# A change to a kernel

A Trainium2 kernel in raw Bass. Each change is traced through the code before it is run; then its result is given, and at the end why.

## The inputs

From the reference program:

~~~python
D_MODEL = 2048
BATCH = 1
SEQ = 256
DEPTH = 2
PLE_DIM = 256
N_EVEN = (DEPTH + 1) // 2
N_ODD = DEPTH // 2
CHUNK = 64
CONV_W = 4
EPS = 1e-6
A_DK = 128
A_WIDTH = D_MODEL // 2
A_HEADS = A_WIDTH // A_DK
A_DV = A_WIDTH // A_HEADS
A_QK = A_HEADS * A_DK
B_WIDTH = D_MODEL // 2
B_BLOCK = 128
B_BLOCKS = B_WIDTH // B_BLOCK
LRU_C = 8.0
C_DK = 128
C_DV = 256
C_WIDTH = D_MODEL
C_HEADS = C_WIDTH // C_DV
C_QK = C_HEADS * C_DK
EVEN_IN = 2 * A_QK + 2 * A_WIDTH + 2 * B_WIDTH
EVEN_MIX = A_WIDTH + B_WIDTH
ODD_IN = 2 * C_QK + 3 * C_WIDTH + 2 * C_HEADS
ODD_MIX = C_WIDTH
N_EVEN_2 = (DEPTH + 1) // 2
N_ODD_2 = DEPTH // 2
N_MEM = 256
ROPE_THETA = 500000.0
ROT_FRAC = 4
Q_BLOCK = 128
MLA_HEADS = 8
MLA_Q_RANK = 512
MLA_KV_RANK = 256
MLA_NOPE = 128
MLA_ROPE = 64
MLA_V = 128
MOBA_HEADS = 8
MOBA_DH = 128
MOBA_BLOCK = 256
MOBA_TOPK = 3
MOBA_QCHUNK = 32
SWA_HEADS = 16
SWA_KV_HEADS = 2
SWA_DH = 64
SWA_WINDOW = 128
DIL_HEADS = 6
DIL_DH = 128
MEM_HEADS = 4
MEM_DH = 128
def setup_inputs(seed=0):
    out = dict(first_inputs(seed))
    for name, value in second_inputs(seed + 1).items():
        if name != "x":
            out[name + "_2"] = value
    return out
def setup_inputs(seed=0):
    import zlib
    import numpy as np
    out = dict(_drawn_inputs(seed))
    spreads = {}
    factors = {'e_norm': 4.604,
     'a_lb_logits': 8.0,
     'a_norm': 7.356,
     'b_conv_b': 3.951,
     'b_b_r': 8.0,
     'b_b_i': 8.0,
     'o_norm': 5.548,
     'c_conv_b': 8.0,
     'c_b_i': 8.0,
     'c_norm': 8.0,
     'ple_norm': 4.487,
     'ev_norm_g_2': 8.0,
     'ev_q_norm_g_2': 8.0,
     'ev_kv_norm_g_2': 8.0,
     'ev_mem_norm_g_2': 8.0,
     'od_norm_g_2': 8.0,
     'od_sinks_2': 48.776,
     'od_mem_norm_g_2': 8.0,
     'final_norm_g_2': 7.852}
    for name, (base, spread) in spreads.items():
        noise = np.random.default_rng([zlib.crc32(name.encode()), seed]).standard_normal(out[name].shape)
        drawn = base * np.exp(spread * noise) if base else spread * noise
        out[name] = __import__('jax').numpy.asarray(drawn.astype(out[name].dtype))
    for name, factor in factors.items():
        out[name] = (out[name] * factor).astype(out[name].dtype)
    return out
~~~

## The kernel

This version passes the check below. Parts that the changes do not touch are left out, as marked.

~~~python
import numpy as np
T = 256
P = 128
D = 2048
KD = D // P
EPS = 1e-6
SLOTS = 4
RAW_SLOTS = 8
CELLS_MAX = 4
PACKED = P // 2
NEG = -1.0e30
def stage_table():
# ... lines 13 to 52 left out
def unit_cells(blocks, nb):
    n = 2 if blocks < 16 else 8 if blocks == 16 else 10
    small, more = divmod(blocks, n)
# ... lines 56 to 77 left out
        self.name, self.x, self.blocks, self.pairs, self.nb = row[:5]
# ... lines 79 to 131 left out
def build(nc, A, out):
# ... lines 133 to 138 left out
    ADD, SUB, MUL, MAX = ALU.add, ALU.subtract, ALU.mult, ALU.max
# ... lines 140 to 142 left out
    with ctx:
        def sb(name, shape, dt=F32):
            return ctx.enter_context(nc.sbuf_tensor(name, shape, dt))
        def sem(name):
            return ctx.enter_context(nc.semaphore(name))
        with nc.sbuf_tensor("oa", [P, 32, T], F32) as oa:
            pass
        xa = sb("xa", [P, 16, 2 * T], F32R)
        with nc.sbuf_tensor("ob", [P, 40, T], F32) as ob:
            pass
        xb = sb("xb", [P, 20, 2 * T], F32R)
        with nc.sbuf_tensor("os", [P, 12, T], F32) as os:
# ... lines 155 to 162 left out
        tb = sb("tb", [P, 2, T])
# ... lines 164 to 172 left out
        small = sb("small", [P, 64])
# ... lines 174 to 181 left out
        ps = ctx.enter_context(nc.psum_tensor("ps", [P, 8, 512], F32))
# ... lines 183 to 187 left out
        def spare(bank):
            return ps[:, bank, :].rearrange("p (a b) -> p a b", b=T)
        sq_next, sq_second = spare(4), spare(5)
        def level_sums(g):
            return ob[:, 8:14, :].rearrange("p a b -> p (a b)") if g == 0 else (
# ... lines 193 to 199 left out
        def wide(ap, n):
            return ap.unsqueeze(2).to_broadcast([P, n, T])
        def along(ap, n):
            return ap.unsqueeze(1).to_broadcast([P, n, T])
        x_loaded = [sem(f"x_loaded{i}") for i in range(8)]
        gain_loaded, ident_loaded = sem("gain_loaded"), sem("ident_loaded")
        cols_loaded, consts_loaded = sem("cols_loaded"), sem("consts_loaded")
        unit_loaded = [sem(f"unit_loaded{i}") for i in range(RAW_SLOTS)]
        act_rounded, unit_used = sem("act_rounded"), sem("unit_used")
        lo_pool, lo_dve = sem("lo_pool"), sem("lo_dve")
        pair_out = sem("pair_out")
        x_ready = sem("x_ready")
        sq_ready, sq_added, sums_ready = sem("sq_ready"), sem("sq_added"), sem("sums_ready")
        sq_folded = sem("sq_folded")
        var_ready, std_ready = sem("var_ready"), sem("std_ready")
        rs_ready, turned_ready, rst_ready = sem("rs_ready"), sem("turned_ready"), sem("rst_ready")
        dve_step, act_step = sem("dve_step"), sem("act_step")
        ones_set = sem("ones_set")
        stream_loaded = [sem("stream_loaded0"), sem("stream_loaded1")]
# ... lines 219 to 227 stand in the diff
        lr_conv, lr_w, lr_pre, lr_act, lr_x = (
            sem("lr_conv"), sem("lr_w"), sem("lr_pre"), sem("lr_act"), sem("lr_x"))
        lr_th, lr_a, lr_sq, lr_fix, lr_root, lr_u = (
            sem("lr_th"), sem("lr_a"), sem("lr_sq"), sem("lr_fix"), sem("lr_root"), sem("lr_u"))
        y_gate, y_done = sem("y_gate"), sem("y_done")
        g_sig = sem("g_sig")
        gained, new_h, hi_ready, gate_sum, gate_sig, h_gained = (
            sem("gained"), sem("new_h"), sem("hi_ready"), sem("gate_sum"), sem("gate_sig"), sem("h_gained"))
        cv_pre, cv_sig, cv_done = sem("cv_pre"), sem("cv_sig"), sem("cv_done")
        mg_split = sem("mg_split")
        mg_in, mg_exp, mg_lf, mg_g, mg_gcols, mg_max = (
            sem("mg_in"), sem("mg_exp"), sem("mg_lf"), sem("mg_g"), sem("mg_gcols"), sem("mg_max"))
        ml_s, ml_mask, ml_e, ml_p, ml_o, ml_h, ml_sums, ml_var, ml_std = (
            sem("ml_s"), sem("ml_mask"), sem("ml_e"), sem("ml_p"), sem("ml_o"), sem("ml_h"),
            sem("ml_sums"), sem("ml_var"), sem("ml_std"))
        ml_sq, ml_sq_sum, ml_den = sem("ml_sq"), sem("ml_sq_sum"), sem("ml_den")
        rope_loaded, kpe_ready = sem("rope_loaded"), sem("kpe_ready")
        at_s, at_neg, at_e, at_p, at_turned, at_pt, at_o, at_done = (
            sem("at_s"), sem("at_neg"), sem("at_e"), sem("at_p"), sem("at_turned"), sem("at_pt"), sem("at_o"),
            sem("at_done"))
# ... lines 248 to 254 left out
        for name, squares, additions in (("x", 8, 7), ("ple0", 8, 7), ("h1", 8, 7), ("mem", 8, 7), ("ple1", 8, 7),
                                         ("first", 16, 14), ("cq", 2, 1), ("ckv", 1, 0), ("x3", 8, 7), ("last", 8, 6)):
# ... lines 257 to 261 left out
        ZX_AT, ZX_END, n = {}, {}, 0
        for slot in range(18):
# ... lines 264 to 278 left out
        class Steps:
            def __init__(self, eng, s):
                self.eng, self.s, self.n = eng, s, 0
            def post(self, ins):
                self.n = self.n + 1
                ins.then_inc(self.s, 1)
            def wait(self):
                self.eng.wait_ge(self.s, self.n)
            def __call__(self, ins):
                self.post(ins)
                self.wait()
# ... lines 290 to 331 left out
        def wait_lo(eng, st, p, q, back=0):
# ... lines 333 to 338 left out
            last = st.pairs - 1
# ... lines 340 to 343 left out
            eng.wait_ge(lo_dve if mine else lo_pool, (p + before) * each + (count - last * each))
        block = ctx.enter_context(nc.Block())
        @block.sync
        def _(sp):
            def load(st):
                wd = A["w_" + st.name]
                def pair(p, par, units=None):
                    for q in units or range(st.upp):
                        at = sum(st.sizes[:q])
                        slot, _, n, unit, _ = unit_of(st, p, par, q)
# ... lines 354 to 358 left out
                        sp.dma_start(raw[:, slot, 0:n], src[:, at:at + n]).then_inc(unit_loaded[slot], 16)
# ... lines 360 to 391 left out
        def _(pool):
            def split(st):
                def pair(p, par, units=None):
                    for q in units or range(st.upp):
                        if (not isinstance(p, int) or p >= st.lo_from) and q in st.lo_dve:
                            continue
                        at, slot, n, unit, _ = unit_of(st, p, par, q)
# ... lines 399 to 420 left out
                def sigmoid_zb(c):
                    zb = ob[:, 32 + 2 * c:34 + 2 * c, :]
                    pool.wait_ge(z_sig, 2 + c // 2)
                    nc.gpsimd.tensor_tensor(zb, zb, ob[:, 28 + 2 * c:30 + 2 * c, :] if c < 2 else
                                            ob[:, 12 + 2 * c:14 + 2 * c, :], MUL).then_inc(z_pool, 1)
# ... lines 426 to 438 left out
        def _(pe):
            mm = nc.tensor.matmul
            def product(st, p, par, new=None, units=None):
# ... lines 442 to 457 left out
                for q in units:
                    cells, slot = st.cells(p, q), unit_of(st, p, par, q)[1]
# ... lines 460 to 508 left out
            def sums(name):
                acc, half = square_sums(name)
# ... lines 511 to 513 left out
                mm(ps[:, 7, half * T:half * T + T], ones[:, :], acc[:, 0, :], start=True, stop=True).then_inc(sums_ready, 1)
# ... lines 515 to 530 left out
            def lru_gates(n):
# ... lines 532 to 538 left out
                for j in range(2):
                    wt = (gs, pt)[j][:, :, :, :].rearrange("p a b c -> p (a b c)")
                    ins = mm(ps[:, 4 + n % 4, j * T:(j + 1) * T], wt[:, n * P:(n + 1) * P], ob[:, n, :],
# ... lines 542 to 555 left out
            def head_sums(c):
                pe.wait_ge(hn_gate, c + 1)
                if c >= 2:
                    pe.wait_ge(hn_mix, c + 1)
                for j in range(2):
                    ins = mm(ps[:, HN_BANK[c], j * T:(j + 1) * T], ones[:, :], w[:, 8 + 2 * c + j, :],
                             start=True, stop=True)
                ins.then_inc(hn_sums, 1)
            for g in range(2):
                for level in range(9):
                    n = 9 * g + level
# ... lines 567 to 577 stand in the diff
                        if level < 8:
                            for tt in range(2):
                                c, size, half = hd * T + tt * P, 2 ** level, P // 2
                                bank, at = 4 + c // 512, c % 512
                                if level == 0:
                                    ins = mm(ps[:, bank, at:at + P], k_[:, hd, tt * P:(tt + 1) * P],
                                             q_[:, hd, tt * P:(tt + 1) * P], start=True, stop=True)
                                elif level == 7:
                                    ins = mm(ps[0:half, bank, at + half:at + P], k_[:, hd, tt * P:tt * P + half],
                                             q_[:, hd, tt * P + half:(tt + 1) * P], start=True, stop=True)
                                else:
                                    for side in range(2):
                                        here = slice(side * half, (side + 1) * half)
                                        to = ps[here, bank, at + side * half:at + (side + 1) * half]
                                        queries = q_[:, hd, tt * P + side * half:tt * P + (side + 1) * half]
                                        to, queries = (ap.rearrange("p (n s) -> p n s", s=size)[:, :, size // 2:size]
                                                       for ap in (to, queries))
                                        ins = mm(to, k_[:, hd, tt * P + side * half:tt * P + (side + 1) * half], queries,
                                                 start=True, stop=True)
                                        if (hd, tt, side) == (3, 1, 0):
                                            ins.then_inc(hg_lv_out, 1)
                        else:
                            ins = mm(ps[:, 4, hd * P:(hd + 1) * P], k_[:, hd, 0:P], q_[:, hd, P:T],
                                     start=True, stop=True)
                    ins.then_inc(hg_lv_out, 1 if 1 <= level <= 6 else 2)
                    if n == 17:
                        head_sums(0)
                    for k, (p, q) in enumerate(ZX_AT[n]):
                        product(zx, p, p % 2, units=(q,))
                        if n == 17 and k == 0:
                            pe.wait_ge(hg_masked, 18)
                            head_sums(1)
                pe.wait_ge(hg_masked, 9 * g + 9)
# ... lines 611 to 662 left out
            def ml_scores(hd):
# ... lines 664 to 668 left out
                mm(ps[:, 5, :], rows_of[:, hd:hd + 1].to_broadcast([P, P]), gm_parts, start=True, stop=True).then_inc(ml_s, 1)
# ... lines 670 to 738 left out
            def attend(couples, gate, a, values_ready, memory_ready=None):
                def chunk(c):
                    p, first, last = gate_chunk(couples, c)
# ... lines 742 to 744 left out
                for c, heads in enumerate(couples):
# ... lines 746 to 748 left out
                    else:
                        p, _, last = gate_chunk(couples, c)
# ... lines 751 to 784 left out
            for b in range(2):
                pe.wait_ge(sq_ready, NORMS["last"][2] + b)
# ... lines 787 to 789 left out
        def _(act):
# ... lines 791 to 800 left out
            def rounded(st, p, q, par=None):
                at, slot, n, unit, loads = unit_of(st, p, par, q)
# ... lines 803 to 805 left out
                if st.packed:
                    af(packed_halves(slot)[0], raw[:, at, 0:n].rearrange("p (c n) -> p c n", n=PACKED),
                       ACT.Copy).then_inc(act_rounded, 1)
                    return
                af(w_hi[:, slot, 0:n], raw[:, at, 0:n], ACT.Copy).then_inc(act_rounded, 1)
# ... lines 811 to 849 left out
            def round_h(name, update, j, par, gain):
# ... lines 851 to 858 left out
                if gain is None:
                    af(x[:, ds(j * 2, 2), 0:T], hp, ACT.Copy).then_inc(hi_ready, 1)
                else:
                    for b in range(2):
                        ins = af(x[:, ds(j * 2 + b, 1), 0:T], hp[:, b:b + 1, :], ACT.Copy,
                                 scale=cols[:, ds(j * 2 + (COL_AT[gain] + b), 1)])
# ... lines 865 to 867 left out
            def gain_stream(name, j, par, src, gain):
                if not (isinstance(j, int) and j < 2):
                    act.wait_ge(x_ready, j + (XR[name] - 1))
                for b in range(2):
                    ins = af(spare(5 - par)[:, b, :], src[:, b, :], ACT.Copy,
                             scale=cols[:, ds(j * 2 + (COL_AT[gain] + b), 1)])
# ... lines 874 to 885 left out
            def x_norm(k):
                j = k - 7
                if 0 <= j < 8:
                    if j > 2:
                        act.wait_ge(sq_added, j - 2)
                    af(spare(6 + j % 2) if j else sq_sum, h[:, 2 * j:2 * j + 2, :], ACT.Square).then_inc(sq_ready, 1)
# ... lines 892 to 899 left out
            def lru_sigmoids(n):
# ... lines 901 to 904 left out
                af(ob[:, 8 + n, :], pre[:, 0:T], ACT.Sigmoid, bias=col("b_b_r", 1, n)).then_inc(lr_act, 1)
                af(pre[:, T:2 * T], pre[:, T:2 * T], ACT.Sigmoid, bias=col("b_b_i", 1, n)).then_inc(lr_act, 1)
            def ein_behind(p, par, q):
                if (p, q) == (2, 2):
                    root("x", RS_LAYER)
                if (p, q) == (3, 1):
                    act.wait_ge(par_in, 1)
                    af(small[:, 0:24], small[:, 0:24], ACT.Exp).then_inc(par_exp, 1)
# ... lines 913 to 915 left out
                if p == 9:
                    r = ob[:, 8 + q, :]
# ... lines 918 to 921 left out
                    af(ps[:, 4 + q // 2, q % 2 * T:(q % 2 + 1) * T], r, ACT.Tanh,
                       scale=small[:, 40 + q:41 + q]).then_inc(lr_th, 1)
                    act.wait_ge(lr_th, q + 1)
                    af(r, r, ACT.Exp, scale=small[:, 48 + q:49 + q]).then_inc(lr_a, 1)
                if p == 10:
                    c = q % 4
                    if q < 4:
                        act.wait_ge(lr_a, 2 * c + 2)
                        af(ob[:, 24 + 2 * c:26 + 2 * c, :], ob[:, 8 + 2 * c:10 + 2 * c, :], ACT.Square).then_inc(lr_sq, 1)
                    else:
                        act.wait_ge(lr_fix, c + 1)
                        af(ps[:, 4 + c, :], ps[:, 4 + c, :], ACT.Sqrt).then_inc(lr_root, 1)
                if p == 11 and q < 4:
                    act.wait_ge(lr_u, q + 1)
                    act.wait_ge(pair_out, STORED["ein"] + 8)
# ... lines 937 to 946 stand in the diff
                    act.wait_ge(pair_out, STORED["ein"] + 9 + c)
# ... lines 948 to 963 stand in the diff
                act.wait_ge(hg_o, g + 1)
                for k in range(2):
                    af(w[:, 8 + 4 * g + 2 * k:10 + 4 * g + 2 * k, :], spare(6 + k), ACT.Square).then_inc(hn_gate, 1)
            def y_high(src, c, k):
                af(xb[:, 2 * k:2 * k + 2, 0:T], src, ACT.Copy).then_inc(y_hi, 1)
            def head_roots(c):
                r = w[:, 8 + 2 * c:10 + 2 * c, :]
                act.wait_ge(hn_sums, c + 1)
                step(af(r, spare(HN_BANK[c]), ACT.Abs_reciprocal_sqrt, bias=small[:, 56:57], scale=1.0 / P))
                af(roots_squared(c), r, ACT.Square).then_inc(hn_std, 1)
            def keep_ple0(p):
                st = ST["ple0"]
                act.wait_ge(unit_used, st.unit0 + (p + 1) * st.upp)
                act.wait_ge(pair_out, st.pair0 + p)
                af(ob[:, 2 * p + 24:2 * p + 26, :], one_bank(st, p), ACT.Copy).then_inc(pair_out, 1)
            def ple_unit(p):
                rounded(ple0, p, 0)
            for slot in range(18):
# ... lines 982 to 989 stand in the diff
                        act.wait_ge(z_dve, 1)
                        af(ob[:, 16:20, :], ob[:, 36:40, :], ACT.Sigmoid).then_inc(z_sig, 1)
                        y_high(w[:, 32:34, :], 0, 0)
# ... lines 993 to 999 stand in the diff
                        y_high(w[:, 34:36, :], 1, 1)
                if slot == 4:
                    act.wait_ge(pair_out, STORED["einz"] + 2)
                    af(ob[:, 16:20, :], w[:, 24:28, :], ACT.Sigmoid).then_inc(z_sig, 1)
                if slot == 10:
                    act.wait_ge(pair_out, STORED["einz"] + 4)
                    af(ob[:, 28:32, :], ob[:, 32:36, :], ACT.Sigmoid).then_inc(z_sig, 1)
            act.wait_ge(pair_out, STORED["einz"] + 7)
            act.wait_ge(z_pool, 3)
            af(ob[:, 28:30, :], w[:, 28:30, :], ACT.Sigmoid).then_inc(z_sig, 1)
# ... lines 1010 to 1017 left out
            af(ob[:, 30:32, :], w[:, 30:32, :], ACT.Sigmoid).then_inc(z_sig, 1)
# ... lines 1019 to 1023 left out
            y_high(spare(HN_BANK[0]), 0, 4)
# ... lines 1025 to 1050 left out
            def keep_ple(p):
# ... lines 1052 to 1055 left out
                af(pl_of(1, p), one_bank(st, p), ACT.Copy).then_inc(pair_out, 1)
# ... lines 1057 to 1095 left out
            def gate_sigmoid(sg, p, par):
                act.wait_ge(gate_sum, p + (GS[sg.name] + 1))
                a = ps[:, banks(sg, par), 0:T]
                af(a, a, ACT.Sigmoid).then_inc(gate_sig, 1)
# ... lines 1100 to 1112 left out
            def conv_sigmoid(p, par):
# ... lines 1114 to 1116 left out
                af(sm[:, par, :, :], spare(4 + par), ACT.Sigmoid).then_inc(cv_sig, 1)
            def mg_behind(p, par, q):
                if p == 0 and q == 4:
                    conv_sigmoid(7, 1)
                if p == 0 and q == 10:
                    act.wait_ge(mg_in, 1)
                    af(w[:, 36, :], w[:, 36, :], ACT.Exp, scale=-1.0).then_inc(mg_exp, 1)
# ... lines 1124 to 1135 left out
                if p == 1 and q == 13:
                    act.wait_ge(mg_g, 2)
                    af(small[:, 0:16], ps[:, 7, 0:16], ACT.Copy).then_inc(mg_gcols, 1)
# ... lines 1139 to 1147 left out
            def head_gates(hd):
# ... lines 1149 to 1152 left out
                af(w[:, 36:38, :], oa[:, 4 * hd:4 * hd + 2, :], ACT.Sigmoid).then_inc(y_gate, 1)
# ... lines 1154 to 1156 left out
            for hd in range(8):
                gates_chunk(3 * hd)
                act.wait_ge(ml_mask, hd + 1)
                for kt in range(2):
                    af(sm[:, 0, kt, kt * P:T], sm[:, 0, kt, kt * P:T], ACT.Exp, scale=-1.0,
                       bias=small[:, 8 * kt + hd:8 * kt + hd + 1]).then_inc(ml_e, 1)
# ... lines 1163 to 1254 left out
            def attend(couples, gate, a, then):
                st = ST[gate]
                def chunk(c, start, end):
                    p, first, last = gate_chunk(couples, c)
# ... lines 1259 to 1268 left out
                for c, heads in enumerate(couples):
                    p, _, last = gate_chunk(couples, c)
# ... lines 1271 to 1324 left out
            def gain_last(j):
                act.wait_ge(sq_ready, j + (NORMS["last"][0] + 1))
                for b in range(2):
                    ins = af(h[:, ds(j * 2 + b, 1), :], h[:, ds(j * 2 + b, 1), :], ACT.Copy,
                             scale=cols[:, ds(j * 2 + (COL_AT["final_norm_2"] + b), 1)])
# ... lines 1330 to 1355 left out
        def _(dve):
            step = Steps(dve, dve_step)
            tt, ts, stt, cp = (nc.vector.tensor_tensor, nc.vector.tensor_scalar, nc.vector.scalar_tensor_tensor,
# ... lines 1359 to 1367 left out
            def lower(st, p, par):
# ... lines 1369 to 1371 left out
                for q in st.lo_dve:
                    at, slot, n, unit, _ = unit_of(st, p, par, q)
# ... lines 1374 to 1387 left out
            def take(st, p, par, dst, scale):
                tt(dst, sums_of(st, p, par), along(rs[:, scale, :], st.nb), MUL).then_inc(pair_out, 1)
# ... lines 1390 to 1403 left out
            def root(name, which, width):
                half = square_sums(name)[1]
                dve.wait_ge(sums_ready, ROOTS[name] + (2 if name in ("first", "cq") else 1))
                ts(ps[:, 6, 0:T], ps[:, 7, half * T:half * T + T], 1.0 / width, EPS, MUL, ADD).then_inc(var_ready, 1)
# ... lines 1408 to 1421 left out
            def lower_x(src, x, kt, count, gain=None):
                hi, lo = (x[:, ds(kt, 2), half * T:(half + 1) * T] for half in range(2))
                if gain is None:
                    tt(lo, src, hi.bitcast(F32), SUB).then_inc(x_ready, 1)
# ... lines 1426 to 1470 left out
            for j in range(1, 8):
                dve.wait_ge(sq_ready, j + 1)
                tt(sq_sum, sq_sum, spare(6 + j % 2), ADD).then_inc(sq_added, 1)
# ... lines 1474 to 1477 left out
            tt(w[:, 32:34, :], a, tb[:, :, :], ADD).then_inc(pair_out, 1)
# ... lines 1479 to 1484 left out
            def bounds_in():
# ... lines 1486 to 1489 left out
                ts(small[:, 16:24], small[:, 40:48], -1.0, None, MUL).then_inc(par_in, 1)
            def bounds_out():
# ... lines 1492 to 1500 left out
                ts(small[:, 48:56], small[:, 40:48], -1.0, None, MUL).then_inc(par_done, 1)
                step(tt(col("ev_norm"), col("ev_norm"), col("final_norm"), MUL))
            def convolve_block(n):
                xb_, xc = w[:, 32 + n, :], ob[:, n, :]
# ... lines 1505 to 1511 left out
                step.post(stt(xc[:, 3:T], xb_[:, 0:T - 3], tap(0), acc[:, 3:T], MUL, ADD))
                cp(xc[:, 0:3], acc[:, 0:3]).then_inc(lr_conv, 1)
            def turned_scale(n, at, count=2):
                dve.wait_ge(turned_ready, n)
                cp(rst[:, at:at + count], ps[:, 7, T:T + count]).then_inc(rst_ready, 1)
                dve.wait_ge(rst_ready, n)
            def values(name, p, scale, *runs):
# ... lines 1519 to 1521 left out
                for t in range(2):
                    at = 0
                    for k, (block, n) in enumerate(runs):
                        ins = ts(w[:, block:block + n, t * P:(t + 1) * P],
                                 ps[:, 2 * par + t, at * P:(at + n) * P].rearrange("p (a b) -> p a b", b=P),
                                 rst[:, scale + t:scale + t + 1], None, MUL)
                        at += n
                        if t == 0 or k < len(runs) - 1:
                            step.post(ins)
# ... lines 1531 to 1541 stand in the diff
                    take(ST["ein"], p, p % 2, w[:, at:at + 2, :], RS_LAYER)
                    dve.wait_ge(pair_out, STORED["ein"] + p + 1)
                if p == 1:
                    dve.wait_ge(pair_out, STORED["ein"] + 1)
                    step(tt(w[:, 32:34, :], w[:, 32:34, :], along(rs[:, RS_LAYER, :], 2), MUL))
                if p == 1:
                    bounds_in()
                if p == 2:
# ... lines 1550 to 1558 left out
                if p in (5, 7):
                    for n in range(2 * p - 10, 2 * p - 6):
                        dve.wait_ge(lr_act, 2 * n + 2)
                        tt(ig[:, n, :], ps[:, 4 + n % 4, T:2 * T], ob[:, n, :], MUL).then_inc(lr_x, 1)
                if p == 8:
                    dve.wait_ge(consts_loaded, 16 * 4)
                    step(cp(lvl[:, :, :].rearrange("p a b -> p (a b)"), ob[:, 36:40, :].rearrange("p a b -> p (a b)")))
                    dve.wait_ge(lr_x, 8)
                if p == 9:
                    for c in range(4):
                        dve.wait_ge(lr_th, 2 * c + 2)
                        dve.wait_ge(lr_sq, c + 1)
                        stt(spare(4 + c), ob[:, 24 + 2 * c:26 + 2 * c, :], 1.0, spare(4 + c), ADD, MUL).then_inc(lr_fix, 1)
                    for c in range(4):
                        dve.wait_ge(lr_root, c + 1)
                        u = ig[:, 2 * c:2 * c + 2, :]
                        tt(u, u, spare(4 + c), MUL).then_inc(lr_u, 1)
                if p == 10:
                    dve.wait_ge(lr_u, 4)
                    for c in range(4):
                        dve.wait_ge(hg_sig, c + 1)
                        qc = q[:, 2 * c:2 * c + 2, :]
                        tt(qc, qc, spare(4 + c), MUL).then_inc(hg_q, 1)
                    for n in range(4):
                        recur(n)
            for n in range(4, 6):
                recur(n)
            for c in range(4):
                dve.wait_ge(hg_sig, 5 + c)
# ... lines 1588 to 1638 stand in the diff
                if level < 8:
                    size = max(2 ** level, 1)
                    later = slice(size // 2, size)
                    nc.vector.copy_predicated(
                        am[:, 0:1024].rearrange("p (c n s) -> p c n s", c=8, s=size)[:, :, :, later],
                        lvl[:, level, :].rearrange("p (n s) -> p n s", s=size)[:, :, later].unsqueeze(1).to_broadcast(
                            [P, 8, P // size, size - size // 2]),
                        ps[:, 4:6, :].rearrange("p a b -> p (a b)").rearrange(
                            "p (c n s) -> p c n s", c=8, s=size)[:, :, :, later],
                    ).then_inc(hg_masked, 1)
                else:
                    cp(am[:, 1024:1536], ps[:, 4, :]).then_inc(hg_masked, 1)
                dve.wait_ge(hg_masked, n + 1)
            def gated_by(c):
                y = w[:, 32 + 2 * c:34 + 2 * c, :]
                dve.wait_ge(z_pool, 3 + c)
                tt(y, y, ob[:, 32 + 2 * c:34 + 2 * c, :], MUL).then_inc(z_dve, 1)
                dve.wait_ge(z_dve, c + 1)
            def results(slot):
                p = ZX_END.get(slot - 1)
                if p is not None:
                    buf, at = (w, 24) if p < 2 else (ob, 28) if p < 6 else (w, 16)
                    store("einz", buf, at, RS_LAYER, p, p + 1)
            def mixed(g, k):
                dve.wait_ge(hn_gate, 2 * g + k + 1)
                for j in range(2):
                    hd = 4 * g + 2 * k + j
                    ins = stt(w[:, hd, :], spare(6 + k)[:, j, :], col("a_norm", 1, hd), w[:, 24 + hd, :], MUL, MUL)
                    if j == 0:
                        step.post(ins)
                ins.then_inc(hn_mix, 1)
            def head_out(c):
                v, r, yc = spare(HN_BANK[c]), w[:, 8 + 2 * c:10 + 2 * c, :], w[:, 2 * c:2 * c + 2, :]
# ... lines 1672 to 1674 left out
                dve.wait_ge(hn_mix, c + 1)
                stt(v, v, -0.5 / P, yc, MUL, MUL).then_inc(hn_y, 1)
                dve.wait_ge(hn_y, c + 1)
            def y_low(src, k):
                dve.wait_ge(y_hi, k + 1)
                lower_x(src, xb, 2 * k, XR["y0"] + k + 1)
            def keep_ple(p):
                st = ST["ple0"]
                dve.wait_ge(unit_used, st.unit0 + (p + 1) * st.upp)
                cp(w[:, 2 * p + 16:2 * p + 18, :], one_bank(st, p)).then_inc(pair_out, 1)
            step(nc.vector.memset(small[:, 56:57], EPS))
# ... lines 1686 to 1714 stand in the diff
                    if g and level in (4, 6):
                        gated_by(level // 2 - 2)
                    masked(g, level)
                    if g and level == 5:
                        y_low(w[:, 32:34, :], 0)
                    if g and level == 8:
                        y_low(w[:, 34:36, :], 1)
                    if level != 7:
# ... lines 1723 to 1730 left out
            step(tt(z, z, ob[:, 30:32, :], MUL))
# ... lines 1732 to 1738 left out
            y_low(spare(HN_BANK[0]), 4)
            head_out(2)
            y_low(spare(HN_BANK[1]), 5)
# ... lines 1742 to 1744 left out
            def tail(l, x_h, x_next, gain_next, x_next_buf):
# ... lines 1746 to 1762 left out
                def gate_pair(p, par, pl=w, pl_at=16):
# ... lines 1764 to 1766 left out
                    tt(a, a, tb[:, :, :], ADD).then_inc(gate_sum, 1)
# ... lines 1768 to 1772 left out
                    step.wait()
# ... lines 1774 to 1788 left out
                late = (lambda p, par: gate_pair(p, par, ob, 24)) if l == 0 else gate_pair
# ... lines 1790 to 1804 left out
            def silu(p, par):
                dve.wait_ge(cv_sig, p + 1)
                tt(w[:, ds(p * 2, 2), :], spare(4 + par), sm[:, par, :, :], MUL).then_inc(cv_done, 1)
# ... lines 1808 to 1841 left out
            for p in range(4):
# ... lines 1843 to 1849 left out
                if p == 0:
                    dve.wait_ge(mg_g, 1)
                    step(nc.vector.tensor_tensor_scan(gm, t2, ps[:, 6, 0:T], 0.0, MUL, MAX))
                    tt(t0, gm, ps[:, 6, T:2 * T], SUB).then_inc(mg_max, 1)
# ... lines 1854 to 1856 left out
            cp(gm_parts, gms).then_inc(mg_split, 1)
            dve.wait_ge(mg_split, 2)
            tt(gm_parts[ROW_LOW:ROW_LOW + 32, :], gms[0:32, :], gm_parts[0:32, :].bitcast(F32), SUB).then_inc(mg_split, 1)
# ... lines 1860 to 1959 left out
            for k, at in ((0, 28), (1, 43)):
                half = slice(k * P // 2, (k + 1) * P // 2)
# ... lines 1962 to 2057 left out
            def attend(couples, gate, a, x_at, x_count):
# ... lines 2059 to 2062 left out
                for c, heads in enumerate(couples):
                    p, _, last = gate_chunk(couples, c)
                    gated, with_sink = last == st.upp, heads[0]["sink"] is not None
                    more = c + 1 < len(couples)
                    if gated:
                        gate = sums_of(st, p, p % 2)
# ... lines 2069 to 2166 left out
def _head(qk, v, o, mask, scale, gate=None, sink=None):
# ... lines 2168 to 2171 left out
MLA_COUPLES = _couples([
    _head([(i, 12 + i, 0, 128), (8 + i // 2, (28, 43)[i % 2], 0, 128)], (20 + i, 0, 128, 0), i, 1, 192.0 ** -0.5,
          gate=(i - 1, i) if i % 2 else None) for i in range(8)])
MOBA_COUPLES = _couples([
    _head([(i, 8 + i, 0, 128)], (16 + i, 0, 128, 0), i, 1, 128.0 ** -0.5,
          gate=(i - 1, i) if i % 2 else None) for i in range(8)] + [
    _head([(24 + i, 35 + i, 0, 128)], (39 + i, 0, 128, 0), 24 + i, None, 128.0 ** -0.5,
          gate=(24 + i - 1, 24 + i) if i % 2 else None) for i in range(4)])
OD_COUPLES = _couples([
    _head([(j, 8, 64 * g, 64)], (9, 64 * g, 64, 64 * g), j, 2, 64.0 ** -0.5, sink=j + 8 * g,
          gate=(j - 1, j) if j % 2 and g else None) for j in range(8) for g in range(2)] + [
    _head([(10 + i, 16 + i, 0, 128)], (22 + i, 0, 128, 0), 10 + i, 3, 128.0 ** -0.5,
          gate=(10 + i - 1, 10 + i) if i % 2 else None) for i in range(6)] + [
    _head([(28 + i, 32 + i, 0, 128)], (36 + i, 0, 128, 0), 28 + i, None, 128.0 ** -0.5,
          gate=(28 + i - 1, 28 + i) if i % 2 else None) for i in range(4)])
# ... lines 2187 to 2198 left out
def constants():
# ... lines 2200 to 2221 left out
    for level in range(1, 8):
        size = 2 ** level
# ... lines 2224 to 2335 left out
~~~

## The check

Each version is built for the chip and then run in the instruction-level simulator with its race detector on. The run must end, and the outputs must be finite and agree with the reference within bounds. A version can fail by a data race, a semaphore race, a deadlock, NaN or inf, wrong values, a read of memory that it has not written, or a refusal by the build. The simulator fills memory that was never written with NaN and refuses most reads of bytes that still belong to an earlier tile.

## Change 1, to the kernel above

~~~diff
--- before.py
+++ after.py
@@ -219,9 +219,9 @@
         out_stored = sem("out_stored")
         h_ready = sem("h_ready")
         par_in, par_exp, par_done = sem("par_in"), sem("par_exp"), sem("par_done")
-        hg_sig, hg_q, hg_logf, hg_qk = sem("hg_sig"), sem("hg_q"), sem("hg_logf"), sem("hg_qk")
-        hg_diff, hg_exp, hg_lv_in, hg_lv_out, hg_masked = (
-            sem("hg_diff"), sem("hg_exp"), sem("hg_lv_in"), sem("hg_lv_out"), sem("hg_masked"))
+        hg_sig, hg_q, hg_forget, hg_qk = sem("hg_sig"), sem("hg_q"), sem("hg_forget"), sem("hg_qk")
+        hg_decay, hg_late, hg_fold, hg_lv_in, hg_lv_out, hg_masked = (
+            sem("hg_decay"), sem("hg_late"), sem("hg_fold"), sem("hg_lv_in"), sem("hg_lv_out"), sem("hg_masked"))
         hg_o, hn_mix = sem("hg_o"), sem("hn_mix")
         hn_sums, hn_std, hn_gate = sem("hn_sums"), sem("hn_std"), sem("hn_gate")
         z_sig, z_pool, z_dve, y_hi, hn_y = sem("z_sig"), sem("z_pool"), sem("z_dve"), sem("y_hi"), sem("hn_y")
@@ -567,11 +567,11 @@
                     if level == 0:
                         pe.wait_ge(hg_q, 4)
                         pe.wait_ge(hg_qk, 4)
-                        pe.wait_ge(hg_logf, 8)
+                        pe.wait_ge(hg_forget, 8)
                         q_, k_ = w[:, 4 * g:4 * g + 4, :], ob[:, 4 * g:4 * g + 4, :]
                     else:
                         pe.wait_ge(hg_lv_in, 8 * g + level)
-                        q_, k_ = ob[:, 20:24, :], ob[:, 24:28, :]
+                        q_ = ob[:, 20:24, :]
                     if n:
                         pe.wait_ge(hg_masked, n)
                     for hd in range(4):
@@ -937,10 +937,16 @@
                     af(spare(4 + q), w[:, 2 * q:2 * q + 2, :], ACT.Sigmoid).then_inc(hg_sig, 1)
             stage("ein", first=2, peel=10, behind=ein_behind)
             stream("p0", 0, 0)
-            grown = ps[:, 6:8, :].rearrange("p a b -> p (a b)")
-            def decay(g, level):
-                act.wait_ge(hg_diff, 8 * g + level)
-                af(grown, grown, ACT.Exp).then_inc(hg_exp, 1)
+            def late_decays(g, level):
+                half = 2 ** (level - 2)
+                def late(ap):
+                    return ap.rearrange("p a b -> p (a b)").rearrange("p (n s) -> p n s", s=2 * half)[:, :, half:half + 1]
+                if level > 2:
+                    act.wait_ge(hg_fold, 6 * g + level - 2)
+                af(late(w[:, 8 + 4 * g:12 + 4 * g, :]), late(ps[:, 6:8, :]), ACT.Copy).then_inc(hg_late, 1)
+            def decays_in():
+                act.wait_ge(hn_mix, 2)
+                af(ps[:, 6:8, :].rearrange("p a (b c) -> p (a b) c", c=T), w[:, 12:16, :], ACT.Copy).then_inc(hg_decay, 1)
             def hgrn_inputs(p, par, q):
                 if p == 0 and 1 <= q <= 4:
                     c = q - 1
@@ -948,16 +954,19 @@
                     act.wait_ge(hg_q, c + 1)
                     af(spare(4 + c), w[:, 8 + 2 * c:10 + 2 * c, :], ACT.Sigmoid, scale=-1.0).then_inc(hg_sig, 1)
                 if p == 0 and 6 <= q <= 9:
-                    c = q - 6
-                    act.wait_ge(hg_qk, c + 1)
-                    af(spare(4 + c), w[:, 8 + 2 * c:10 + 2 * c, :], ACT.Sigmoid).then_inc(hg_sig, 1)
-                hd = 16 * p + q - 10
-                if 0 <= hd < 8:
-                    act.wait_ge(hg_sig, 9 + hd // 2)
-                    af(w[:, 8 + hd, :], spare(4 + hd // 2)[:, hd % 2, :], ACT.Ln, bias=small[:, 24 + hd:25 + hd],
-                       scale=small[:, 32 + hd:33 + hd]).then_inc(hg_logf, 1)
+                    c = (q - 4) % 4
+                    act.wait_ge(hg_qk, q - 5)
+                    af(spare(4 + (c + 2) % 4), w[:, 8 + 2 * c:10 + 2 * c, :], ACT.Sigmoid).then_inc(hg_sig, 1)
+                i = 16 * p + q - 10
+                if 0 <= i < 8:
+                    hd = (i + 4) % 8
+                    act.wait_ge(hg_sig, 9 + i // 2)
+                    gate = spare(4 + i // 2)[:, hd % 2, :]
+                    af(w[:, 8 + hd, :] if hd >= 4 else gate, gate, ACT.Identity, bias=small[:, 24 + hd:25 + hd],
+                       scale=small[:, 32 + hd:33 + hd]).then_inc(hg_forget, 1)
                 if (p, q) == (1, 6):
-                    decay(0, 1)
+                    act.wait_ge(hg_lv_in, 1)
+                    late_decays(0, 2)
             stage("einv", peel=2, behind=hgrn_inputs)
             zx, ple0 = ST["einz"], ST["ple0"]
             def head_squares(g):
@@ -982,8 +991,8 @@
                 g, level = divmod(slot, 9)
                 for k, (p, q) in enumerate(ZX_AT[slot]):
                     rounded(zx, p, q)
-                    if k == len(ZX_AT[slot]) - 1 and 1 <= level < 8:
-                        decay(g, level + 1)
+                    if k == len(ZX_AT[slot]) - 1 and 1 <= level <= 5:
+                        late_decays(g, level + 2)
                     if slot == 14 and k == 1:
                         act.wait_ge(pair_out, STORED["einz"] + 6)
                         act.wait_ge(z_pool, 2)
@@ -993,7 +1002,7 @@
                     if slot == 9 and k == 2:
                         head_squares(0)
                     if slot == 9 and k == 3:
-                        decay(1, 1)
+                        decays_in()
                     if slot == 17 and k == 0:
                         act.wait_ge(hg_lv_in, 16)
                         act.wait_ge(z_dve, 2)
@@ -1531,11 +1540,7 @@
                 ins.then_inc(pair_out, 1)
             def recur(n):
                 step.post(nc.vector.tensor_tensor_scan(y_lru[:, n, :], r_[:, n, :], ig[:, n, :], 0.0, MUL, ADD))
-            def log_sums(hd):
-                dve.wait_ge(hg_logf, hd + 1)
-                b_ = w[:, 8 + hd, :]
-                step.post(nc.vector.tensor_tensor_scan(b_, kept, b_, 0.0, MUL, ADD))
-            q, kk, kept = w[:, 0:8, :], ob[:, 0:8, :], tb[:, 0, :]
+            q, kk = w[:, 0:8, :], ob[:, 0:8, :]
             for p in range(12):
                 at = 32 + 2 * p if p < 4 else 2 * p - 8
                 if p:
@@ -1588,51 +1593,35 @@
                 tt(kk[:, 2 * c:2 * c + 2, :], spare(4 + c), wide(oml[:, 2 * c:2 * c + 2], 2), MUL).then_inc(hg_qk, 1)
             for n in range(6, 8):
                 recur(n)
-            step(nc.vector.memset(kept, 1.0))
-            for c in range(1, 4):
-                step.post(nc.vector.memset(kept[:, 64 * c:64 * c + 1], 0.0))
-            step.wait()
-            for hd in range(4):
-                log_sums(hd)
-            grown = ps[:, 6:8, :].rearrange("p a b -> p (a b)")
-            def differences(g, level):
-                b = w[:, 8 + 4 * g:12 + 4 * g, :].rearrange("p a b -> p (a b)")
-                size = 2 ** level
-                half = size // 2
-                ev = grown.rearrange("p (n s) -> p n s", s=size)
-                bv = b.rearrange("p (n s) -> p n s", s=size)
-                n = 1024 // size
-                if level <= 6:
-                    mid = bv[:, :, half - 1:half].to_broadcast([P, n, half])
-                    step.post(tt(ev[:, :, half:size], bv[:, :, half:size], mid, SUB))
-                    ins = tt(ev[:, :, 0:half], mid, bv[:, :, 0:half], SUB)
-                elif level == 7:
-                    step.post(cp(ev[:, :, 64:128], bv[:, :, 64:128]))
-                    ins = tt(ev[:, :, 0:64], bv[:, :, 63:64].to_broadcast([P, n, 64]), bv[:, :, 0:64], SUB)
-                else:
-                    def last(c):
-                        return bv[:, :, 64 * c + 63:64 * c + 64].to_broadcast([P, n, 64])
-                    step.post(cp(ev[:, :, 128:192], bv[:, :, 128:192]))
-                    step.post(tt(ev[:, :, 192:256], bv[:, :, 192:256], last(2), ADD))
-                    step.post(tt(ev[:, :, 64:128], last(1), bv[:, :, 64:128], SUB))
-                    step(tt(ev[:, :, 0:64], last(0), bv[:, :, 0:64], SUB))
-                    ins = tt(ev[:, :, 0:64], ev[:, :, 0:64], last(1), ADD)
-                ins.then_inc(hg_diff, 1)
-            def scaled(g, level):
-                qg, kg = w[:, 4 * g:4 * g + 4, :], ob[:, 4 * g:4 * g + 4, :]
-                dve.wait_ge(hg_exp, 8 * g + level)
-                if level > 1:
-                    dve.wait_ge(hg_lv_out, 2 * (9 * g + level))
-                elif g:
+            decays = ps[:, 6:8, :].rearrange("p a b -> p (a b)")
+            def first_queries(g):
+                if g:
                     dve.wait_ge(hg_lv_out, 18)
-                size = 2 ** level
-                def halves(ap):
-                    return ap.rearrange("p a b -> p (a b)").rearrange("p (n s) -> p n s", s=size)
-                lh, rh_, e = slice(0, size // 2), slice(size // 2, size), ps[:, 6:8, :]
-                step.post(tt(halves(ob[:, 20:24, :])[:, :, rh_], halves(qg)[:, :, rh_], halves(e)[:, :, rh_], MUL))
-                tt(halves(ob[:, 24:28, :])[:, :, lh], halves(kg)[:, :, lh], halves(e)[:, :, lh],
-                   MUL).then_inc(hg_lv_in, 1)
+                f = w[:, 12:16, :] if g else ps[:, 6:8, :].rearrange("p a (b c) -> p (a b) c", c=T)
+                tt(ob[:, 20:24, :], w[:, 4 * g:4 * g + 4, :], f, MUL).then_inc(hg_lv_in, 1)
+                dve.wait_ge(hg_lv_in, 8 * g + 1)
+            def carried(g, level):
+                half = 2 ** (level - 2)
+                def blocks(ap):
+                    return ap.rearrange("p (n s) -> p n s", s=2 * half)
+                def flat(ap):
+                    return blocks(ap.rearrange("p a b -> p (a b)"))
+                qb, kb, f = flat(ob[:, 20:24, :]), flat(ob[:, 4 * g:4 * g + 4, :]), blocks(decays)
+                dve.wait_ge(hg_lv_out, 2 * (9 * g + level))
+                if g and level == 2:
+                    dve.wait_ge(hg_decay, 1)
+                if level < 8:
+                    dve.wait_ge(hg_late, 5 * g + level - 1)
+                early, late = f[:, :, 0:1], f[:, :, half:half + 1]
+                shape = [P, 512 // half, half]
+                step.post(tt(qb[:, :, half:2 * half], qb[:, :, half:2 * half], early.to_broadcast(shape), MUL))
+                tt(kb[:, :, 0:half], kb[:, :, 0:half], late.to_broadcast(shape), MUL).then_inc(hg_lv_in, 1)
                 dve.wait_ge(hg_lv_in, 8 * g + level)
+                step.wait()
+                if level < 8:
+                    tt(early, early, blocks(w[:, 8 + 4 * g:12 + 4 * g, :].rearrange("p a b -> p (a b)"))[
+                        :, :, half:half + 1], MUL).then_inc(hg_fold, 1)
+                    dve.wait_ge(hg_fold, 6 * g + level - 1)
             def masked(g, level):
                 n, am = 9 * g + level, level_sums(g)
                 dve.wait_ge(hg_lv_out, 2 * (n + 1))
@@ -1686,29 +1675,25 @@
             step(nc.vector.memset(level_sums(0)[:, 0:1024], 0.0))
             dve.wait_ge(hg_q, 4)
             dve.wait_ge(hg_qk, 4)
-            dve.wait_ge(hg_logf, 8)
-            differences(0, 1)
+            dve.wait_ge(hg_forget, 8)
+            first_queries(0)
             streamed("p0", 0, 0, None, xs, 0)
             values("einv", 0, RST_X, (16, 4))
-            for hd in range(4, 8):
-                log_sums(hd)
-            step.wait()
             values("einv", 1, RST_X, (20, 4))
             for g in range(2):
                 if g:
                     step(nc.vector.memset(level_sums(1)[:, 0:1024], 0.0))
+                    first_queries(1)
                     dve.wait_ge(hg_o, 1)
                     dve.wait_ge(z_pool, 2)
                     for k in range(2):
                         mixed(0, k)
                     dve.wait_ge(hn_mix, 2)
-                    differences(1, 1)
                 masked(g, 0)
                 for level in range(1, 9):
-                    scaled(g, level)
-                    if level < 8:
-                        differences(g, level + 1)
-                    else:
+                    if level > 1:
+                        carried(g, level)
+                    if level == 8:
                         results(9 * g + 7)
                     if level == 1:
                         results(9 * g)
~~~

### Trace

1. The diff, in order.
   - Semaphores: `hg_logf`, `hg_diff` and `hg_exp` go; `hg_forget`, `hg_decay`, `hg_late` and `hg_fold` come.
   - PE: level 0 waits `hg_forget` 8. For levels 1 to 8, `k_` stays `ob[:, 4g:4g+4]` instead of `ob[:, 24:28]`; `q_` stays `ob[:, 20:24]`.
   - ACT: `late_decays` copies from banks 6 and 7 into `w[8:16]`, and `decays_in` copies `w[12:16]` into banks 6 and 7.
   - ACT `hgrn_inputs`: the sigmoids are permuted over banks 4 to 7, and Ln becomes Identity.
   - ACT slots: late copies at levels 1 to 5; `decays_in` at slot 9, k 3.
   - DVE: `log_sums` and `kept` go.
   - DVE: `differences` and `scaled` become `first_queries` and `carried`.
   - DVE main loop: reordered to match.

2. Do the gate banks line up? At q=6, c=2 and `w[12:14]` goes to bank 4 after `hg_qk` 1. At q=7, c=3 goes to bank 5 after 2. At q=8 and q=9, c=0 and c=1 go to banks 6 and 7 after 3 and 4. Each bank's earlier reader is the DVE `kk` product of the same number, so it is finished. Then i=0 gives hd=4, wait `hg_sig` 9, bank 4, out to `w[12]`. i=4 gives hd=0, bank 6 in place after 11. i=7 gives hd=3, bank 7 second half after 12. Heads 0 to 3 thus lie in order in banks 6 and 7, and heads 4 to 7 in `w[12:16]`. Identity is one of the cheap functions that the Trainium skill (ScalarE: Activation LUTs) puts in every set, and its bias and scale are `[P,1]` operands. Legal.

3. Is the product algebra right? Level 1 needs q1·f1 and k0 alone; `first_queries` multiplies every query by its own f. At level 2, half=1: in each pair, odd queries take `early`=f0 and even keys take `late`=f1. For a block of four, q3 holds f2f3 and k0 holds f1. The fold makes f0 := f0·f1. At level 3, half=2: queries 2 and 3 take f0f1, keys 0 and 1 take f[2]=f2f3. At level 8, half=64 over blocks of 128: `early` and `late` are products of 64, both left by the level 7 fold. PE then reads keys 0..127 and queries 128..255, which are complete. Values agree with the old exponentials, without the cumulative logs.

4. Shapes and operand rules. At half=1, `[P,512,1]` against `[P,512,1]`; at half=64, `[P,8,64]`. The products take one SBUF and one PSUM input; the fold takes PSUM `early` and SBUF `w`. The PSUM page allows VectorE only one PSUM tensor input, and each instruction has exactly one.

5. Semaphore counts.
   - `hg_late`: group 0 has levels 2..7, so 6 copies; group 1 has levels 3..7, so 5. `5 * g + level - 1` gives 1 at (0,2), 6 at (0,7), 6 at (1,2), 7 at (1,3) and 11 at (1,7). All match.
   - `hg_fold`: 6 per group. ACT at (0,3) waits 1, at (1,3) waits 7; DVE at (1,2) waits 7 after its own fold. Match.
   - `hg_lv_in`: one from `first_queries` and seven from `carried`, so 8 per group. `hg_lv_out` waits are 2·(9g+level): 4 at (0,2), after level 1 has completed.

6. Can it deadlock? `late_decays(0, 2)` at (1,6) waits `hg_lv_in` 1, issued by DVE once `hg_forget` is 8, which ACT finished issuing at (1,1). In slot 1, ACT waits fold 1, which needs PE level 1 and `hg_late` 1, both earlier. In slot 9, `decays_in` waits `hn_mix` 2, which needs `hn_gate` from k==2 just before. No cycle among the printed lines.

7. Banks 6 and 7 between ACT and DVE. ACT's late copy follows the fold, or at (0,2) `hg_lv_in` 1, and DVE touches the banks again only after `hg_late`. In between it works on banks 4 and 5 in `masked`. `decays_in` writes after `mixed` has read, and `carried(1, 2)` waits `hg_decay` 1. PE writes outputs there only after `hg_masked` 9 or 18. Ordered.

8. Same-engine hazards on DVE: `step.wait()` and the `hg_lv_in` wait stand before the fold, and the fold is waited for. The removed `step(memset(kept))` had also waited for `recur(7)`; the `step(memset(small[:, 56:57], EPS))` now does. Closed.

9. `w[8:12]` for group 0: the late copy at (0,2) follows sigmoids 11 and 12, waited for by the Identities. `head_squares(0)` rewrites it after `hg_o`, which follows `hg_masked` 9, hence after the last fold. `w[12:16]` is rewritten by `late_decays(1,3)` after fold 7, which follows both the `first_queries(1)` read and the `decays_in` read. Closed.

10. The keys are now read by PE from `ob[4:8]` until level 8 of group 1. Who else writes those bytes? `ob` is opened and closed with `pass`, and then `xb` is allocated. `ob` takes 40·256·4 = 40960 bytes per partition, `xb` 20·512·4 = 40960, so `xb` takes the freed address. `xb` row r covers `ob` rows 2r and 2r+1. `y_high(src, c, k)` writes `xb[:, 2k:2k+2, 0:T]`: k=0 covers `ob` rows 0 and 2, k=1 covers rows 4 and 6. Those are the keys of heads 4 and 6.

11. Row 0 and 2 first: that write follows `z_dve` 1, from `gated_by(0)` in group 1 at level 4. Group 0's keys are dead by then. It is ordered.

12. Rows 4 and 6: `if slot == 17 and k == 0:`, ACT waits `hg_lv_in` 16 and `z_dve` 2, then issues `y_high(w[34:36, ...], 1, 1)`. `hg_lv_in` 16 is incremented by `carried(1, 8)`. It once meant that DVE had finished reading `ob[4:8]` into `ob[24:28]`. Now it is exactly the signal at which PE starts level 8: `pe.wait_ge(hg_lv_in, 8 * g + level)` = 16, then `k_[:, hd, 0:P]` from `ob[4+hd]`. Both engines are released by one value; PE reads rows 4 and 6 while ACT writes them.

13. Is another edge there? `z_dve` 2 comes from `gated_by(1)` before `masked(1, 6)`, too early. The `rounded` call ahead of the write can depend at most on PE using previously issued units. Level 8's matmuls precede slot 17's own products on PE, and that unit needs this rounding first, so no completed product from slot 17 can be what ACT waited for. Slot 16's products precede level 8. Nothing after level 8, such as `hg_lv_out` 36 or `hg_masked` 18, is waited for by ACT. `y_low(w[34:36], 1)` on DVE is after `masked(1, 8)` and safe. The write stays unordered with the read.

14. Weighing: the arithmetic, counts and PSUM handovers hold. The unordered pair at slot 17 is present on every schedule for a race detector, ahead of any wrong value in heads 4 and 6. The forecast is a data race on `ob` rows 4 and 6 under `xb`, between ACT's `y_high` and PE's level 8 matmuls.

Verdict before the run: it fails with a data race (chance of passing: 5 in 100).

### Result

The version failed with a data race.

~~~text
RaceCondition: Single-core race (core 0)
READ(ob) without proper synchronization with prior op WRITE(xb) which is Activation instruction #299, but this READ is only synchronized with Activation instructions through #297.
Prior Instruction I-18078 : ACT Activation wait:S[z_dve]>=2 out=[dt.float32r@xb_set+1024:[[10240, 128], [512, 2], [1, 256]]] in=[dt.float32@w_set+8704:[[11264, 128], [1, 512]], 0, 1, 0] func=ActivationFunctionType.Copy  update:S[y_hi]++1
Current Instruction I-7586 :  PE Matmult wait:S[hg_masked]>=17 out=[dt.float32@ps_set+2048:[[4096, 128], [1, 128]]] in=[dt.float32@ob_set+5248:[[10240, 128], [1, 128]], dt.float32@ob_set+1024:[[10240, 128], [1, 128]]] start_tensor_calc=True stop_tensor_calc=True tile_size=(128, 128) tile_position=(0, 0) 
~~~

## Trying a fix

Step 12 found this. I-18078, waiting `z_dve` 2, is the slot-17 `y_high` write through `xb` at offset 1024, `ob` row 4; I-7586, waiting `hg_masked` 17, is head 4's level 8 matmul reading it. ACT must wait for level 8's completion, `hg_lv_out` 36.

~~~diff
--- before.py
+++ after.py
@@ -1005,5 +1005,5 @@
                         decays_in()
                     if slot == 17 and k == 0:
-                        act.wait_ge(hg_lv_in, 16)
+                        act.wait_ge(hg_lv_out, 36)
                         act.wait_ge(z_dve, 2)
                         y_high(w[:, 34:36, :], 1, 1)
~~~

Each of the 18 levels adds 2 to `hg_lv_out`, so 36 comes only with the last level 8 matmul, after all reads of rows 4 and 6, and no increment follows it. The new risk is a deadlock, but that matmul precedes slot 17's products and needs only earlier roundings and `carried(1, 8)`. A second fault hidden behind this race, or values outside the bounds, remains possible; a pass is much likelier. Chance of passing: 88 in 100.

The patched version passed the check.

The run confirms that `hg_lv_out` 36 removes the race, that nothing deadlocks, and that the values stay within bounds; the patched version was not run on a chip. The patch cures the fault and keeps the whole change. It gives up the overlap of PE's level 8 with this write and with ACT's later slot 17 work. Moving the wait and the write together to a larger `k` would also order the write, if slot 17 has such a unit; its table is left out.

## Why change 1 failed

The deciding rule comes from the code and the message: a write into reused bytes must be ordered after the completion of every earlier read of them. Before the change, `scaled` had by `hg_lv_in` 16 read the keys into `ob[:, 24:28, :]`, and PE read that copy. A chip would be harmed: the Trainium skill's architecture overview calls unsynchronized concurrent access to the same memory a real hazard, and ACT could overwrite keys before PE loads them.

The trace in hindsight. The forecast before the run was right. Steps 10 and 12 decided it. One statement is false, without bearing on the verdict: step 4 says that each instruction has exactly one PSUM input, but `first_queries(1)` multiplies `w[:, 4 * g:4 * g + 4, :]` by `w[:, 12:16, :]` and has none, which the one-PSUM-input rule also allows. Step 13 rested partly on left-out lines, since the body of `rounded` is not printed in full; the message settles that doubt, for it has the write, Activation instruction #299, run before PE's read, which was synchronized only through #297. The patched version, which alters only this wait, also bears out the counts, gate banks and PSUM handovers of steps 2 to 9 as far as a simulator pass can. The trace named no second fault, and none showed after the patch.

To carry over. When a change drops a staging copy so that another engine reads the source in place, find every later write over the source's bytes, aliases included, and check that it is ordered after the new reader's completion, not only after the old copy's.
